# A change to a kernel

A Trainium2 kernel in raw Bass. Each change is traced through the code before it is run; then its result is given, and at the end why.

## The inputs

From the reference program:

~~~python
D_MODEL = 1024
BATCH = 1
SEQ = 256
DEPTH = 2
EPS = 1e-6
HEAD_DIM = 64
ROPE_THETA = 10000.0
BLOCK = 128
SWA_HEADS = 8
SWA_KV_HEADS = 2
SWA_WINDOW = BLOCK
DSA_HEADS = 8
DSA_KV_HEADS = 2
IDX_HEADS = 4
IDX_DIM = 64
DSA_TOPK = 256
RET_HEADS = 4
RET_KEY_DIM = 64
RET_VAL_DIM = 128
RET_CHUNK = 128
POOL_WINDOWS = (2, 4, 8, 16)
POOL_GROUP_DIM = 128
N_BRANCH = 4
BRANCH_WIDTH = 512
MEM_LEN = 256
X_HEADS = 4
X_HEAD_DIM = D_MODEL // X_HEADS
D_FF = (7 * D_MODEL) // 2
N_EXPERTS = 8
TOP_K = 2
IN_SIZES = (
    SWA_HEADS * HEAD_DIM, SWA_KV_HEADS * HEAD_DIM, SWA_KV_HEADS * HEAD_DIM,
    DSA_HEADS * HEAD_DIM, DSA_KV_HEADS * HEAD_DIM, DSA_KV_HEADS * HEAD_DIM,
    IDX_HEADS * IDX_DIM, IDX_DIM, IDX_HEADS,
    RET_HEADS * RET_KEY_DIM, RET_HEADS * RET_KEY_DIM, RET_HEADS * RET_VAL_DIM, RET_HEADS * RET_VAL_DIM,
    len(POOL_WINDOWS) * POOL_GROUP_DIM,
    N_BRANCH * D_MODEL,
)
D_IN = sum(IN_SIZES)
kernel_name = "hybrid_gated_parallel_mixer_block"
def setup_inputs(seed: int = 0) -> dict:
    key = jax.random.key(seed)
    ks = jax.random.split(key, 24)
    f32 = jnp.float32
    n_dense = (DEPTH + 1) // 2
    n_moe = DEPTH // 2
    n_pool = len(POOL_WINDOWS)
    xw = X_HEADS * X_HEAD_DIM
    def dense(k, shape, fan_in):
        return jax.random.normal(k, shape, f32) * (fan_in ** -0.5)
    def gain(k, shape, scale=0.02):
        return 1.0 + scale * jax.random.normal(k, shape, f32)
    return {
        "x": jax.random.normal(ks[0], (BATCH, SEQ, D_MODEL), f32),
        "mem": jax.random.normal(ks[1], (BATCH, MEM_LEN, D_MODEL), f32),
        "positions": jnp.arange(SEQ, dtype=jnp.int32)[None, :]
        + jax.random.randint(ks[2], (BATCH, 1), 0, 1024, dtype=jnp.int32),
        "norm_mix": gain(ks[3], (DEPTH, D_MODEL)),
        "w_in": dense(ks[4], (DEPTH, D_MODEL, D_IN), D_MODEL),
        "attn_sink": 0.5 * jax.random.normal(ks[5], (DEPTH, SWA_HEADS), f32),
        "w_branch": dense(ks[6], (DEPTH, N_BRANCH, BRANCH_WIDTH, D_MODEL), BRANCH_WIDTH),
        "w_out": dense(ks[7], (DEPTH, D_MODEL, D_MODEL), D_MODEL),
        "pool_w": dense(ks[8], (DEPTH, n_pool, POOL_GROUP_DIM, POOL_GROUP_DIM), POOL_GROUP_DIM),
        "pool_scale": gain(ks[9], (DEPTH, n_pool * POOL_GROUP_DIM), 0.1),
        "norm_cross": gain(ks[10], (DEPTH, D_MODEL)),
        "norm_mem": gain(ks[11], (DEPTH, D_MODEL)),
        "w_xq": dense(ks[12], (DEPTH, D_MODEL, xw), D_MODEL),
        "w_xkv": dense(ks[13], (DEPTH, D_MODEL, 2 * xw), D_MODEL),
        "w_xo": dense(ks[14], (DEPTH, xw, D_MODEL), xw),
        "norm_ffn": gain(ks[15], (DEPTH, D_MODEL)),
        "dense_w_gu": dense(ks[16], (n_dense, D_MODEL, 2 * D_FF), D_MODEL),
        "dense_w_down": dense(ks[17], (n_dense, D_FF, D_MODEL), D_FF),
        "router_w": dense(ks[18], (n_moe, D_MODEL, N_EXPERTS), D_MODEL),
        "moe_w_gu": dense(ks[19], (n_moe, N_EXPERTS, D_MODEL, 2 * D_FF), D_MODEL),
        "moe_w_down": dense(ks[20], (n_moe, N_EXPERTS, D_FF, D_MODEL), D_FF),
        "norm_final": gain(ks[21], (D_MODEL,)),
    }
def setup_inputs(seed=0):
    import zlib
    import numpy as np
    out = dict(_drawn_inputs(seed))
    spreads = {}
    factors = {'attn_sink': 4.372, 'norm_cross': 2.667, 'norm_final': 2.747}
    for name, (base, spread) in spreads.items():
        noise = np.random.default_rng([zlib.crc32(name.encode()), seed]).standard_normal(out[name].shape)
        drawn = base * np.exp(spread * noise) if base else spread * noise
        out[name] = __import__('jax').numpy.asarray(drawn.astype(out[name].dtype))
    for name, factor in factors.items():
        out[name] = (out[name] * factor).astype(out[name].dtype)
    return out
~~~

## The kernel

This version passes the check below. Parts that the changes do not touch are left out, as marked.

~~~python
import math
from contextlib import ExitStack
import numpy as np
import concourse.bass as bass
from concourse import mybir
F32 = mybir.dt.float32
F32R = mybir.dt.float32r
I32 = mybir.dt.int32
U32 = mybir.dt.uint32
ALU = mybir.AluOpType
ACT = mybir.ActivationFunctionType
AX = mybir.AxisListType
P = 128
# ... lines 14 to 29 left out
SLOTS = 6
CYCLE = 6
LEAD = 5
# ... lines 33 to 35 left out
UNIT = 512
XUNITS = 4
XW = [1024, 1024, 1024, 512]
# ... lines 39 to 47 left out
        for half in range(2):
# ... lines 49 to 69 left out
        self.sem, self.steps = sem, list(steps)
# ... lines 71 to 95 left out
def build(nc, x_in, mem_in, positions, norm_mix, w_in, attn_sink, w_branch, w_out, pool_w, pool_scale,
# ... lines 97 to 107 left out
    CH = {c.name: c for c in CHUNKS}
# ... lines 109 to 120 left out
    with ctx:
# ... lines 122 to 127 left out
        def sem(name):
            return ctx.enter_context(nc.semaphore(name))
# ... lines 130 to 134 left out
        raw, low_in_place = sb_shared("raw", [P, SLOTS, 4, UNIT], "low_in_place", [P, SLOTS, 4, UNIT])
        w_hi = sb("w_hi", [P, SLOTS, 4, UNIT], F32R)
# ... lines 137 to 164 left out
        eps_sb = sb("eps_sb", [P, 1])
# ... lines 166 to 182 left out
        rrt = sb("rrt", [P, NT, 4])
# ... lines 184 to 215 left out
        final_gain = raw[:, SLOTS - 1, 0:2, :].rearrange("p a n -> p (a n)")
# ... lines 217 to 233 left out
        gain_rows = area_b[0:72, 1024:1024 + P]
# ... lines 235 to 238 left out
        red2 = view(area_b, 256, NT, 32)
        over = view(area_b, 320, NT, 32)
        inv_freq = view(area_b, 384, 32)
        bank = [ctx.enter_context(nc.psum_tensor(f"bank{i}", [P, 512], F32)) for i in range(8)]
        def acc(c, t):
            return bank[2 * c.parity + t]
        def small(layer, name):
# ... lines 246 to 251 stand in the diff
        final_landed = sem("final_landed")
        stored = sem("stored")
        raw_landed = [sem(f"raw_landed{i}") for i in range(SLOTS)]
        kv_landed = [sem(f"kv_landed{i}") for i in range(2)]
        hi_done = sem("hi_done")
        lo_done = sem("lo_done")
        block_used = sem("block_used")
# ... lines 259 to 262 left out
        consts_ready = sem("consts_ready")
# ... lines 264 to 334 left out
        def number(b):
            return b[0] * CYCLE + b[1]
# ... lines 337 to 361 left out
        def chunk_source(name, i, layer):
            rows = slice(i * 512, (i + 1) * 512)
            def w1(a, lo, n):
                return a[layer, rows, lo:lo + n].rearrange("(k p) n -> p k n", p=P)
            if name == "kv":
                return w1(w_in, 512, 256)
            if name == "kv second":
                return w1(w_in, 1280, 256)
            starts = {"pu": (3396, 512), "idx": (1536, 324), "bq": (768, 512), "aq": (0, 512), "rqk": (1860, 512),
                      "rv": (2372, 512), "rg": (2884, 512)}
            if name in starts:
                return w1(w_in, *starts[name])
            if name.startswith("gate"):
                branch, half = "ABCD".index(name[4]), int(name[5])
                return w1(w_in, 3908 + branch * 1024 + half * 512, 512)
            if name.startswith("up"):
                branch, half = "ABCD".index(name[2]), int(name[3])
                return w_branch[layer, branch, :, half * 512:(half + 1) * 512].rearrange("(k p) n -> p k n", p=P)
            lo = int(name[-1]) * 512
            return w1({"out": w_out, "xkv": w_xkv, "xq": w_xq, "xo": w_xo}[name[:-1]], lo, 512)
# ... lines 382 to 385 left out
        def down_source(w, e, unit, half):
            return w[bass.ds(e, 1), bass.ds(unit * UNIT, UNIT), half * 512:(half + 1) * 512].rearrange(
                "a (k p) n -> p (a k) n", p=P)
        def expert_source(e, o):
            which, v, i = JOB[o]
            if which == "d":
                row = v * XW[0] + i * 2 * P
                return moe_w_down[0, bass.ds(e, 1), row:row + 2 * P, :].rearrange("a (k p) n -> p (a k) n", p=P)
# ... lines 394 to 410 left out
        def used_at(b):
            return number(b) + (1 + SLOTS)
# ... lines 413 to 429 left out
        def f32_of(ap):
            return ap.bitcast(F32)
        @block.sync
        def _(sp):
            def start(dst, src, landed=inputs_landed):
                sp.dma_start(dst, src).then_inc(landed, 16)
            def load_block(b, src, width=UNIT):
                sp.wait_ge(block_used, number(b) + 1)
                sp.dma_start(raw[:, slot(b), :, 0:width], src).then_inc(raw_landed[slot(b)], 16)
            def load_expert(e, o, base, after_use=False):
                b = (base, o)
                if after_use:
                    sp.wait_ge(block_used, number(b) + 1)
                else:
                    sp.wait_ge(lo_done, number(b) + 1)
                sp.dma_start(expert_raw(b).rearrange("p (k n) -> p k n", n=XW[JOB[o][1]] if JOB[o][0] != "d" else D),
                             expert_source(e, o)).then_inc(raw_landed[slot(b)], 16)
            def load_planned(n):
                layer, c, i = PLANNED[n]
                if layer == "dense":
                    which, u, j = c
                    if which == "d":
                        load_block((0, n), down_source(dense_w_down, 0, u, j))
                    else:
                        load_block((0, n), gu_source(dense_w_gu, 0, u, "gu".index(which), j))
                elif c.name == "kv":
                    load_block((0, n), chunk_source("kv", i, layer), 256)
# ... lines 457 to 469 stand in the diff
            load_planned(2)
            load_planned(3)
            start(tok[:, :, :], mem_in[0].rearrange("(t p) d -> p t d", p=P), mem_landed)
            start(rw[:, :, :], router_w[0].rearrange("(k p) e -> p k e", p=P))
            start(sink_sb[:, :, :], attn_sink.rearrange("(a l) h -> a l h", a=1).broadcast_to([P, DEPTH, 8]))
            start(pw[:, :, :], pool_w[0].rearrange("g c d -> c g d"), pool_w_landed)
            for n in range(4, LAYER_BLOCKS):
                load_planned(n)
            start(pw[:, :, :], pool_w[1].rearrange("g c d -> c g d"), pool_w_landed)
            for n in range(LAYER_BLOCKS, LAYER_BLOCKS + MIX_BLOCKS):
                load_planned(n)
# ... lines 481 to 483 left out
            for o in range(len(JOB)):
                load_expert(0, o, job_base(0), o < SLOTS)
# ... lines 486 to 503 left out
            for o in range(LEAD):
                sp.wait_ge(lo_done, number((job_base(n_more + E), o)) + 1)
                sp.sem_inc(raw_landed[o], 16)
            sp.wait_ge(lo_done, number((job_base(n_more + E), SLOTS - 1)) + 1)
# ... lines 508 to 514 left out
        def _(gp):
# ... lines 516 to 522 left out
            step(gp.memset(eps_sb[:, :], EPS))
# ... lines 524 to 527 left out
            gp.sem_inc(consts_ready, 1)
# ... lines 529 to 533 left out
            gp.sem_inc(consts_ready, 1)
# ... lines 535 to 561 left out
            gp.affine_select(out=mask_a[:, :], in_=mask_c[:, :], compare_op=ALU.is_ge, fill=NEG, base=-1,
                             pattern=[[1, T]], channel_multiplier=-1).then_inc(consts_ready, 1)
            def shape_decay():
# ... lines 565 to 569 left out
                gp.tensor_scalar(decay[:, :, :], decay[:, :, :], 0.125, None, ALU.mult).then_inc(consts_ready, 1)
# ... lines 571 to 600 left out
            gp.affine_select(out=triu, in_=ones, compare_op=ALU.is_gt, fill=0.0, base=0,
                             pattern=[[1, P]], channel_multiplier=-1).then_inc(consts_ready, 1)
# ... lines 603 to 630 left out
        def _(act):
            def hi(b, width=UNIT):
                act.wait_ge(raw_landed[slot(b)], landed_at(b))
                act.wait_ge(block_used, number(b) + 1)
                act.activation(w_hi[:, slot(b), :, 0:width], raw[:, slot(b), :, 0:width], ACT.Copy).then_inc(hi_done, 1)
            def expert_hi_of(b):
                act.wait_ge(raw_landed[slot(b)], landed_at(b))
                act.wait_ge(block_used, number(b) + 1)
                act.activation(expert_hi(b), expert_raw(b), ACT.Copy).then_inc(hi_done, 1)
            def hi_planned(n):
                if n >= len(PLANNED):
                    expert_hi_of((EXPERTS_BASE, n - len(PLANNED)))
                    return
                layer, c, i = PLANNED[n]
                if layer == "dense":
                    hi((0, n))
                    return
                if c.name == "kv":
                    act.wait_ge(kv_landed[i], (layer + 1) * 16)
                hi((0, n), c.n)
            def square_sum(src, junk, own, turn, step):
                act.activation(junk[:, 0, :], src[:, 0, :], ACT.Square, accum_out=ss[:, 0:1]).then_inc(own.sem, 1)
                act.wait_ge(own.sem, own.at(turn, step))
            def root_of_mean(own, other, turn, step):
                act.wait_ge(other.sem, other.at(turn, step))
                act.activation(rt[:, :], ss[:, :], ACT.Sqrt, bias=eps_sb[:, 0:1], scale=1.0 / D).then_inc(own.sem, 1)
# ... lines 657 to 672 left out
            def split_rows(layer, name, dst, t):
                act.wait_ge(small_full.sem, full_at(layer, name))
                act.activation(dst[:, :, t * P:(t + 1) * P],
                                         small(layer, name)[:, :].rearrange("p (k n) -> p k n", k=4), ACT.Copy).then_inc(act_hi.sem, 1)
            def split_pair(layer, name, dst, q):
                act.wait_ge(small_full.sem, full_at(layer, name))
                act.activation(dst[:, 0, 2 * q:2 * q + 2, :],
                                         small(layer, name)[:, :].rearrange("p (k n) -> p k n", k=2), ACT.Copy).then_inc(act_hi.sem, 1)
# ... lines 681 to 684 left out
            def copy_small(layer, name, dst, n):
                act.wait_ge(small_full.sem, full_at(layer, name))
                src = small(layer, name)[:, 0:n * P].rearrange("p (k n) -> p k n", k=n)
                act.activation(dst, src, ACT.Copy).then_inc(bank_sem(layer, name), 1)
            def evac(layer, c, dst, rs, func=ACT.Copy):
                act.wait_ge(block_used, chunk_at(layer, c.name))
# ... lines 691 to 725 left out
            def retention_sums(layer):
# ... lines 727 to 733 left out
                act.activation(rrt[:, :, :], rss[:, :, :], ACT.Sqrt, bias=eps_sb[:, 0:1], scale=1.0 / P).then_inc(ret_act.sem, 1)
# ... lines 735 to 745 left out
            def queries(layer, q):
                act.wait_ge(small_full.sem, full_at(layer, f"xq{q}"))
                act.activation(qT_x[:, 2 * q:2 * q + 2, :],
                               small(layer, f"xq{q}")[:, :].rearrange("p (k n) -> p k n", k=2), ACT.Copy).then_inc(bank_sem(layer, f"xq{q}"), 1)
            def first_layer_extras(name, i):
                if (name, i) == ("pu", 0):
                    act.wait_ge(consts_ready, 2)
# ... lines 753 to 755 left out
                elif (name, i) == ("pu", 1):
                    for q in range(4):
                        act.wait_ge(small_full.sem, full_at(0, f"w{q}"))
                        act.activation(memT[:, 2 * q:2 * q + 2, :], small(0, f"w{q}")[:, :].rearrange("p (k n) -> p k n", k=2),
                                       ACT.Copy).then_inc(bank_sem(0, f"w{q}"), 1)
# ... lines 761 to 768 left out
            def work(layer, name, i):
# ... lines 770 to 778 left out
                elif at == ("idx", 1):
                    if layer == 0:
                        act.wait_ge(trig_step, TRIG_SINES)
                    for j in range(2):
                        act.wait_ge(small_full.sem, full_at(layer, f"pool{j}"))
                        (act.activation(pooled_t[:, 2 * j:2 * j + 2, :],
                                               small(layer, f"pool{j}")[:, :].rearrange("p (g n) -> p g n", g=2), ACT.Copy)).then_inc(bank_sem(layer, f"pool{j}"), 1)
# ... lines 786 to 842 left out
                elif at == ("upA1", 0):
                    act.wait_ge(block_used, chunk_at(layer, "upA1"))
# ... lines 845 to 849 left out
                elif at == ("upB1", 0):
                    act.wait_ge(block_used, chunk_at(layer, "upB1"))
# ... lines 852 to 902 left out
            def router_rows(name, q):
                act.wait_ge(small_full.sem, full_at(1, name))
                for i, k in enumerate((2 * q, 2 * q + 1)):
                    ins = act.activation(feed_t[:, k, :], small(1, name)[:, i * T:(i + 1) * T], ACT.Copy,
                                         scale=gain_at(1, "ffn", k))
                ins.then_inc(bank_sem(1, name), 1)
            def dense_work(which, u, i):
# ... lines 910 to 913 left out
                if which == "g" and i == 1:
# ... lines 915 to 918 left out
                    act.wait_ge(block_used, used_at(dense_block("g", u, 1)))
# ... lines 920 to 929 left out
            def hidden_turned(u, first):
                act.wait_ge(dense_tr.sem, dense_tr.at(u, "tr"))
                for t in range(NT):
                    src = bank[first + t][:, :].rearrange("p (k n) -> p k n", k=4)
                    ins = act.activation(hidden_t(0, u)[:, :, t * P:(t + 1) * P], src, ACT.Copy)
                ins.then_inc(dense_hi.sem, 1)
            def expert_work(j, o, first):
                which, v, i = JOB[o]
                turn = j * XUNITS + v
                if which == "g" and last_piece(v, i):
                    act.wait_ge(block_used, used_at((job_base(j), o)))
# ... lines 941 to 947 left out
                elif first and (which, v, i) == ("d", 0, 1):
                    act.wait_ge(tables_full, 1)
                    act.activation(last_pick_t, bank[4][:, P:P + T].rearrange("p (t n) -> p t n", t=NT), ACT.Copy).then_inc(last_pick_turned, 1)
# ... lines 951 to 954 left out
                elif (which, v, i) == ("d", XUNITS - 1, 1):
                    gathered(j + 1, 1)
                    act.wait_ge(block_used, used_at((job_base(j), o)))
# ... lines 958 to 960 left out
                    act.activation(y_sb[:, 0:512], bank[6][:, :], ACT.Copy, scale=gate_now[:, 0:1])
                    act.activation(y_sb[:, 512:1024], bank[7][:, :], ACT.Copy, scale=gate_now[:, 0:1]).then_inc(y_copied.sem, 1)
            def expert_turned(turn, v):
                act.wait_ge(ffn_tr.sem, ffn_tr.at(turn, "tr"))
                for h in range(XW[v] // 512):
                    ins = act.activation(expert_hid_t(0, v)[:, 4 * h:4 * h + 4, :],
                                         bank[4 + h][:, :].rearrange("p (k n) -> p k n", k=4), ACT.Copy)
                ins.then_inc(ffn_hi.sem, 1)
            def gathered(j, i):
                act.wait_ge(gather_full.sem, gather_full.at(j, ("low", "high")[i]))
                for k in range(4):
                    ins = act.activation(stat0[:, 0, 4 * i + k, 0:P], bank[4 + i][:, k * P:(k + 1) * P], ACT.Copy,
                                         scale=gain_at(1, "ffn", 4 * i + k))
                ins.then_inc(gather_hi.sem, 1)
            def expert_job(j, first):
                for o in range(len(JOB)):
                    expert_work(j, o, first)
                    if first and JOB[o] == ("g", 0, 1):
# ... lines 979 to 993 stand in the diff
                    if layer == 0:
                        first_layer_extras(c.name, i)
                    if (layer, c.name, i) != (DEPTH - 1, "xo1", 1):
                        hi_planned(layer * LAYER_BLOCKS + c.numbers[i] + LEAD)
                if layer == 0:
                    for n, step in enumerate(DENSE):
                        dense_work(*step)
                        hi_planned(MIX_BLOCKS + n + LEAD)
            act.wait_ge(norm_dve.sem, norm_dve.at(1, "ffn inv"))
            act.activation(tok[:, 0, :], x[:, 0, :], ACT.Copy, scale=rs_ffn[:, 0:1])
            act.activation(tok[:, 1, :], x[:, 1, :], ACT.Copy, scale=rs_ffn[:, 1:2]).then_inc(tokens_act, 1)
            hi_planned(len(PLANNED) - 1 + LEAD)
# ... lines 1006 to 1016 left out
            act.activation(rt[:, :], ss[:, :], ACT.Sqrt, bias=eps_sb[:, 0:1], scale=1.0 / D).then_inc(ends_act.sem, 1)
        @block.vector
        def _(dve):
            def lo(b, width=UNIT):
                dve.wait_ge(hi_done, number(b) + 1)
                dve.tensor_tensor(in_place_lo(b)[:, :, 0:width], raw[:, slot(b), :, 0:width],
                                  f32_of(w_hi[:, slot(b), :, 0:width]), ALU.subtract).then_inc(lo_done, 1)
            def lo_planned(n):
                if n >= len(PLANNED):
                    return
                layer, c, i = PLANNED[n]
                lo((0, n), UNIT if layer == "dense" else c.n)
# ... lines 1029 to 1031 left out
            def expert_lo(b):
                dve.wait_ge(hi_done, number(b) + 1)
                dve.wait_ge(block_used, number(b) + (1 + SLOTS - EXPERT_LO))
                dve.tensor_tensor(expert_low(b), expert_raw(b), f32_of(expert_hi(b)), ALU.subtract).then_inc(lo_done, 1)
            def scale_of_rows(src, junk, rs, own, other, turn, pre):
                dve.scalar_tensor_tensor(out=junk[:, 1, :], in0=src[:, 1, :], scalar=1.0, in1=src[:, 1, :],
# ... lines 1038 to 1046 left out
            def angles():
                dve.wait_ge(inputs_landed, 3 * 16)
                dve.wait_ge(consts_ready, 2)
# ... lines 1050 to 1066 left out
            def split_gain(layer, name, dst, kind, q):
                dve.wait_ge(act_hi.sem, act_hi.at(layer, name))
                for i, k in enumerate((2 * q, 2 * q + 1)):
                    ins = dve.scalar_tensor_tensor(out=dst[:, 1, k, :], in0=small(layer, name)[:, i * T:(i + 1) * T],
                                                   scalar=gain_at(layer, kind, k), in1=f32_of(dst[:, 0, k, :]),
                                                   op0=ALU.mult, op1=ALU.subtract)
# ... lines 1073 to 1081 left out
            def split_rows(layer, name, k0, t):
                dve.wait_ge(act_hi.sem, act_hi.at(layer, name))
                cols = slice(t * P, (t + 1) * P)
                (dve.tensor_tensor(stat1[:, 1, k0:k0 + 4, cols],
                                          small(layer, name)[:, :].rearrange("p (k n) -> p k n", k=4),
                                          f32_of(stat1[:, 0, k0:k0 + 4, cols]), ALU.subtract)).then_inc(bank_sem(layer, name), 1)
            def split_pair(layer, name, dst, q):
                dve.wait_ge(act_hi.sem, act_hi.at(layer, name))
                (dve.tensor_tensor(dst[:, 1, 2 * q:2 * q + 2, :],
                                          small(layer, name)[:, :].rearrange("p (k n) -> p k n", k=2),
                                          f32_of(dst[:, 0, 2 * q:2 * q + 2, :]), ALU.subtract)).then_inc(bank_sem(layer, name), 1)
# ... lines 1093 to 1099 left out
            def rotate(layer, name):
                c = CH[name]
                n = ROPE_CHUNKS.index(name)
                dve.wait_ge(block_used, chunk_at(layer, name))
                if layer == 0 and n == 0:
                    dve.wait_ge(trig_step, TRIG_SINES)
                for t in range(NT):
                    if n:
                        dve.wait_ge(rope_add.sem, rope_add.at(layer, f"{ROPE_CHUNKS[n - 1]}{t}"))
                    src, scale = acc(c, t), rs_mix[:, t:t + 1]
# ... lines 1110 to 1162 left out
            def soft_start(layer, g):
# ... lines 1164 to 1188 left out
                if g[0] == "a":
# ... lines 1190 to 1193 left out
                    dve.tensor_tensor(sds[:, :], sink_sb[:, layer, :], sm[:, :], ALU.subtract).then_inc(sig.sem, 1)
# ... lines 1195 to 1215 left out
            def retention_decayed(layer):
                if layer == 0:
                    dve.wait_ge(consts_ready, 4)
# ... lines 1219 to 1223 left out
            def retention_normed(layer):
                dve.wait_ge(ret_act.sem, ret_act.at(layer, "root"))
                dve.reciprocal(rrs[:, :, :], rrt[:, :, :]).then_inc(ret_dve.sem, 1)
                dve.wait_ge(ret_dve.sem, ret_dve.at(layer, "inv"))
                dve.wait_ge(acc_free[CH["rg"].parity].sem, acc_free[CH["rg"].parity].at(layer, "rg"))
                for t in range(NT):
                    for h in range(4):
                        cols = slice(h * P, (h + 1) * P)
# ... lines 1232 to 1235 left out
            def gated(layer, name):
                branch, half, c = name[2], int(name[3]), CH[name]
                cols = slice(half * 512, (half + 1) * 512)
                dve.wait_ge(acc_free[CH[f"gate{branch}{half}"].parity].sem, acc_free[CH[f"gate{branch}{half}"].parity].at(layer, f"gate{branch}{half}"))
                dve.wait_ge(block_used, chunk_at(layer, name))
# ... lines 1241 to 1245 left out
                if branch != "D":
                    dve.tensor_tensor(merged[:, :, cols], merged[:, :, cols], gate[:, :, :], ALU.add).then_inc(up_added.sem, 1)
            def residual(layer, name):
                c, half = CH[name], int(name[-1])
                if (layer, name) != (DEPTH - 1, "xo1"):
                    dve.wait_ge(block_used, chunk_at(layer, name))
                for t in range(NT):
                    if (layer, name, t) == (DEPTH - 1, "xo1", 0):
                        dve.wait_ge(first_rows, 1)
                    elif (layer, name, t) == (DEPTH - 1, "xo1", 1):
                        dve.wait_ge(block_used, chunk_at(layer, name))
# ... lines 1257 to 1286 left out
            def work_of(layer, name, i):
# ... lines 1288 to 1307 left out
                elif at == ("aq", 0):
                    if layer == 0:
                        dve.wait_ge(consts_ready, 3)
# ... lines 1311 to 1435 left out
            def hidden_split(u, first):
                dve.wait_ge(dense_hi.sem, dense_hi.at(u, "hi"))
                for t in range(NT):
                    cols = slice(t * P, (t + 1) * P)
                    src = bank[first + t][:, :].rearrange("p (k n) -> p k n", k=4)
                    ins = dve.tensor_tensor(hidden_t(1, u)[:, :, cols], src, f32_of(hidden_t(0, u)[:, :, cols]), ALU.subtract)
                ins.then_inc(dense_lo.sem, 1)
            def dense_work(which, u, i):
# ... lines 1444 to 1450 left out
                if which == "u" and i == 1:
                    dve.wait_ge(dense_silu.sem, dense_silu.at(u, "silu"))
                    dve.wait_ge(block_used, used_at(dense_block("u", u, 1)))
# ... lines 1454 to 1459 left out
                if which == "d":
# ... lines 1461 to 1465 left out
                    dve.wait_ge(block_used, used_at(dense_block("d", u, i)))
# ... lines 1467 to 1470 left out
            def expert_work(j, o, first):
                which, v, i = JOB[o]
                turn = j * XUNITS + v
                if which == "u" and last_piece(v, i):
                    dve.wait_ge(ffn_silu.sem, ffn_silu.at(turn, "silu"))
                    dve.wait_ge(block_used, used_at((job_base(j), o)))
# ... lines 1477 to 1514 left out
            def gathered(j, i):
                dve.wait_ge(gather_hi.sem, gather_hi.at(j, ("low", "high")[i]))
                for k in range(4):
                    kt = 4 * i + k
# ... lines 1519 to 1534 left out
            row, last_at, last_job = rt_area[:, 252:256].rearrange("p (t k) -> p t k", t=NT), rt_area[:, 256:258], rt_area[:, 258:259]
            def route():
                made[0] = 0
                dve.wait_ge(route_full, 1)
                dve.wait_ge(consts_ready, 5)
# ... lines 1540 to 1570 left out
            def route_overfull():
# ... lines 1572 to 1575 left out
                step(dve.tensor_tensor(earlier, incl, over_e, ALU.subtract))
# ... lines 1577 to 1592 left out
            def route_jobs():
                step(dve.tensor_scalar(spill, place, float(P), None, ALU.is_ge))
                step(dve.scalar_tensor_tensor(out=place, in0=spill, scalar=-float(P), in1=place, op0=ALU.mult, op1=ALU.add))
                step(dve.scalar_tensor_tensor(out=extra, in0=extra, scalar=float(E), in1=expert, op0=ALU.add, op1=ALU.subtract))
# ... lines 1597 to 1600 left out
                step(dve.scalar_tensor_tensor(out=row, in0=the_job, scalar=float(P), in1=place, op0=ALU.mult, op1=ALU.add))
                step(dve.scalar_tensor_tensor(out=row, in0=row, scalar=float(P), in1=other, op0=ALU.add, op1=ALU.mult))
                step(dve.tensor_copy(token_row[:, :].rearrange("p (t k) -> p t k", t=NT), row))
# ... lines 1604 to 1637 left out
                        routing_left(o)
                    expert_lo((job_base(j), o + LOW_LEAD))
            dve.sem_inc(lo_done, SLOTS)
            dve.wait_ge(setup_full, 1)
            dve.tensor_copy(gains[:, :], bank[0][:, 0:72]).then_inc(setup_free, 1)
# ... lines 1643 to 1652 stand in the diff
                    work_of(layer, c.name, i)
                    lo_planned(layer * LAYER_BLOCKS + c.numbers[i] + LEAD)
                    if (layer, c.name, i) != (DEPTH - 1, "xo1", 1):
                        first_expert_lows(layer * LAYER_BLOCKS + c.numbers[i])
                if layer == 0:
                    for n, step_ in enumerate(DENSE):
                        dense_work(*step_)
                        lo_planned(MIX_BLOCKS + n + LEAD)
# ... lines 1661 to 1684 left out
        def _(pe):
            def product(dst, stationary, k, cols, b, low, kt, n, start, stop):
                x_hi, x_lo = stationary[:, 0, k, cols], stationary[:, 1, k, cols]
                wh, wl = w_hi[:, slot(b), kt, 0:n], low[:, kt, 0:n]
                pe.matmul(dst, x_hi, wh, start=start, stop=False)
# ... lines 1690 to 1705 stand in the diff
                    before = SMALL[layer][i - 4]
                    pe.wait_ge(bank_sem(layer, before), emptied_at(layer, before))
                return small(layer, name)
            def emptied(layer, name):
                pe.wait_ge(bank_sem(layer, name), emptied_at(layer, name))
            def released(layer, name):
                pe.wait_ge(acc_sem(CH[name]), released_at(layer, CH[name]))
            def transposes(layer, name, tiles):
                b = opened(layer, name)
                for i, src in enumerate(tiles):
                    ins = pe.transpose(b[:, i * P:(i + 1) * P], src, ident[:, :])
                ins.then_inc(small_full.sem, 1)
            def rows_t(layer, name, src, q):
                transposes(layer, name, [src[:, t, k * P:(k + 1) * P] for k in (2 * q, 2 * q + 1) for t in range(NT)])
            def scores_of(layer, g):
# ... lines 1721 to 1723 left out
                for i in range(0, banks, 2):
                    pair = [opened(layer, f"s_{g}_{i + r}") for r in range(2)]
                    for j in range(hn):
                        for r, b in enumerate(pair):
                            h = first_head(g, i + r) + j
                            rows = slice(r * 64, r * 64 + 64)
# ... lines 1730 to 1740 left out
            def outs_of(layer, g):
                t, which = int(g[1]), (0 if g[0] == "a" else 1)
                b = opened(layer, f"o_{g}")
                for i in range(max(0, 2 * (t + 1) - 4), 2 * (t + 1)):
                    emptied(layer, f"p_{g}_{i}")
# ... lines 1746 to 1750 left out
            def index_logits(layer, t):
                nk = P * (t + 1)
                pair = [opened(layer, name) for name in (("lg1a", "lg1b") if t else ("lg0a", "lg0b"))]
                for j in range(2):
                    for i, b in enumerate(pair):
                        rows = slice(i * 64, i * 64 + 64)
# ... lines 1757 to 1767 left out
            def pooled(layer):
                released(layer, "pu")
                if layer == 0:
                    pe.wait_ge(consts_ready, 3)
                for i in range(2):
                    b = opened(layer, f"pool{i}")
                    for j in range(2):
                        g, at = 2 * i + j, j * T
                        cols = slice(g * P, (g + 1) * P)
                        pe.matmul(b[:, at:at + P], pu_rv[:, 0, cols], pool_m0[:, g, 0:P], start=True, stop=True)
                        pe.matmul(b[:, at + P:at + T], pu_rv[:, 1, cols], pool_m1[:, g, :], start=True, stop=False)
                        ins = pe.matmul(b[:, at + P:at + P + 16], pu_rv[:, 0, cols], pool_m0[:, g, P:144],
                                        start=False, stop=True)
                    ins.then_inc(small_full.sem, 1)
            def pool_mixed(layer):
                pe.wait_ge(pool_w_landed, (layer + 1) * 16)
                for i in range(2):
                    b = opened(layer, f"pooly{i}")
                    emptied(layer, f"pool{i}")
# ... lines 1787 to 1802 left out
            def retention_outs(layer):
                released(layer, "rv")
                for t in range(NT):
                    b = opened(layer, f"ro{t}")
                    for h in range(4):
                        if t == 0:
                            emptied(layer, f"st{h}")
                        cols = slice(h * P, (h + 1) * P)
# ... lines 1811 to 1850 left out
            def mix_rows(half):
                pe.wait_ge(dense_acc.sem, dense_acc.at(UNITS - 1, f"half{half}"))
# ... lines 1853 to 1867 left out
            def after(layer, name, i):
# ... lines 1869 to 1906 left out
                elif at == ("upD1", 0):
                    outs_of(layer, "a1")
                    emptied(layer, "ro0")
                    emptied(layer, "ro1")
# ... lines 1911 to 1913 left out
                elif at == ("gateC0", 1):
                    emptied(layer, "o_a1")
# ... lines 1916 to 1926 left out
                elif at == ("gateA1", 1):
                    emptied(layer, "o_b1")
# ... lines 1929 to 1953 left out
                elif at == ("xq1", 1):
                    for name in ("xk0", "xk1", "xq0", "xq1"):
                        emptied(layer, name)
# ... lines 1957 to 1961 left out
                elif at == ("xkv2", 1):
                    cross_probs(layer, 0)
                    for name in ("xk2", "xk3", "xq2", "xq3"):
                        emptied(layer, name)
# ... lines 1966 to 1970 left out
            def router_products(half):
                if half == 0:
                    pe.wait_ge(inputs_landed, 3 * 16)
                    pe.wait_ge(consts_ready, 5)
                for k in range(4 * half, 4 * half + 4):
                    if k % 2 == 0:
                        emptied(1, f"f{k // 2}")
                    for t in range(NT):
                        ins = pe.matmul(bank[t][:, 0:8], feed_t[:, k, t * P:(t + 1) * P], rw[:, k, :],
                                        start=(k == 0), stop=(k == KD - 1))
                if half:
                    ins.then_inc(route_full, 1)
            def ready(layer, name, i):
# ... lines 1984 to 1989 stand in the diff
                    pe.wait_ge(mem_split.sem, mem_split.at(layer, "high" if i else "low"))
            def stationary_of(name):
                if name.startswith("up"):
                    return stat1, (0 if name[2] in "DA" else 4)
                if name.startswith("xkv") or name.startswith("xo"):
# ... lines 1995 to 2017 left out
            def dense_unit_block(which, u, i):
                b = dense_block(which, u, i)
                if which == "d":
                    if i == 0:
                        pe.wait_ge(dense_lo.sem, dense_lo.at(u, "lo"))
                    if u:
                        pe.wait_ge(dense_acc.sem, dense_acc.at(u - 1, f"half{i}"))
# ... lines 2025 to 2032 left out
                if u == 0 and which == "g":
                    emptied(0, "f3" if i else "f1")
# ... lines 2035 to 2041 left out
            def expert_products(b, dsts, stationary, k0, cols, ktiles, first, last):
                wh, wl = expert_hi(b), expert_low(b)
                for k in range(ktiles):
                    x_hi, x_lo = stationary[:, 0, k0 + k, cols], stationary[:, 1, k0 + k, cols]
                    for h, dst in enumerate(dsts):
                        at = slice((k * len(dsts) + h) * 512, (k * len(dsts) + h) * 512 + 512)
# ... lines 2048 to 2051 left out
                ins.then_inc(block_used, 1)
            def expert_block(j, o, first):
# ... lines 2054 to 2068 left out
                pe.wait_ge(lo_done, number(b) + (1 + SLOTS))
                if which == "d":
                    expert_products(b, [bank[6], bank[7]], stat1, 2 * i, slice((v % 2) * P, (v % 2) * P + P),
                                    2, v == 0 and i == 0, v == XUNITS - 1 and last_piece(v, i))
                else:
                    two, ktiles = 2 * "gu".index(which), KD // pieces(v)
                    expert_products(b, [bank[two + h] for h in range(XW[v] // 512)], stat0, ktiles * i, slice(0, P),
# ... lines 2076 to 2099 left out
            def gather(i):
                for k in range(4):
                    kt = 4 * i + k
                    for t in range(NT):
                        ins = pe.matmul(bank[4 + i][:, k * P:(k + 1) * P], tok[:, t, kt * P:(kt + 1) * P],
                                        pick[:, t, :], start=(t == 0), stop=(t == NT - 1))
                ins.then_inc(gather_full.sem, 1)
            def turn_gathered(i):
                for k in range(4):
                    kt = 4 * i + k
                    ins = pe.transpose(bank[4 + i][:, k * P:(k + 1) * P], got[:, kt * P:(kt + 1) * P], ident[:, :])
# ... lines 2111 to 2119 left out
            def scatter(t, first):
                for half in range(2):
                    ins = pe.matmul(bank[first + half][:, :], last_pick_t[:, t, :], y_sb[:, half * 512:(half + 1) * 512],
                                    start=True, stop=True)
                ins.then_inc(scatter_full, 1)
            def expert_job(j, first):
                for o in range(len(JOB)):
                    expert_block(j, o, first)
                    expert_after(j, o, first)
            pe.sem_inc(block_used, SLOTS)
# ... lines 2130 to 2137 stand in the diff
                for c, i in ORDER:
                    mix_block(layer, c, i)
                if layer == 0:
                    for step in DENSE:
                        dense_unit_block(*step)
            member = rt_area[:, 96:112].rearrange("p (t e) -> p t e", t=NT)
# ... lines 2144 to 2162 left out
_INS = ["x", "mem", "positions", "norm_mix", "w_in", "attn_sink", "w_branch", "w_out", "pool_w", "pool_scale",
        "norm_cross", "norm_mem", "w_xq", "w_xkv", "w_xo", "norm_ffn", "dense_w_gu", "dense_w_down", "router_w",
# ... lines 2165 to 2180 left out
~~~

## The check

Each version is built for the chip and then run in the instruction-level simulator with its race detector on. The run must end, and the outputs must be finite and agree with the reference within bounds. A version can fail by a data race, a semaphore race, a deadlock, NaN or inf, wrong values, a read of memory that it has not written, or a refusal by the build. The simulator fills memory that was never written with NaN and refuses most reads of bytes that still belong to an earlier tile.

## Change 1, to the kernel above

~~~diff
--- before.py
+++ after.py
@@ -246,6 +246,9 @@
             return bank[4 + small_bank[layer][name]]
         x_landed = sem("x_landed")
         gains_landed = sem("gains_landed")
+        first_landed = sem("first_landed")
+        first_hi = sem("first_hi")
+        first_lo = sem("first_lo")
         mem_landed = sem("mem_landed")
         inputs_landed = sem("inputs_landed")
         pool_w_landed = sem("pool_w_landed")
@@ -457,13 +460,12 @@
                     sp.dma_start(raw[:, n % SLOTS, :, 256:512], chunk_source("kv second", i, layer)).then_inc(kv_landed[i], 16)
                 else:
                     load_block((0, n), chunk_source(c.name, i, layer), c.n)
-            start(x[:, :, :], x_in[0].rearrange("(t p) d -> p t d", p=P), x_landed)
-            start(gain_rows[0:16, :], norm_mix.rearrange("l (k p) -> (l k) p", p=P), gains_landed)
-            start(gain_rows[16:32, :], norm_cross.rearrange("l (k p) -> (l k) p", p=P), gains_landed)
-            start(gain_rows[32:48, :], norm_mem.rearrange("l (k p) -> (l k) p", p=P), gains_landed)
-            start(gain_rows[48:64, :], norm_ffn.rearrange("l (k p) -> (l k) p", p=P), gains_landed)
-            start(gain_rows[64:72, :], pool_scale.rearrange("l (k p) -> (l k) p", p=P), gains_landed)
-            load_planned(0)
+            for half in range(2):
+                cols = slice(half * 512, (half + 1) * 512)
+                start(x[:, :, cols], x_in[0, :, cols].rearrange("(t p) d -> p t d", p=P), x_landed)
+            first_block = chunk_source("pu", 0, 0)
+            start(raw[:, 0, 0:2, :], first_block[:, 0:2, :], first_landed)
+            start(raw[:, 0, 2:4, :], first_block[:, 2:4, :], raw_landed[0])
             load_planned(1)
             sp.dma_start(pos_i[:, :], positions[0].rearrange("(t p) -> p t", p=P),
                          allow_slow_non_contiguous=True).then_inc(inputs_landed, 16)
@@ -979,15 +981,27 @@
                         act.wait_ge(route_dve, ROUTE_DIFF)
                         act.activation(rt_exp, rt_diff, ACT.Exp).then_inc(route_act, 1)
                     expert_hi_of((job_base(j), o + LEAD))
+            def first_block_hi():
+                act.wait_ge(first_landed, 16)
+                act.wait_ge(block_used, 1)
+                for kt in range(4):
+                    if kt == 2:
+                        act.wait_ge(raw_landed[0], 16)
+                    ins = act.activation(w_hi[:, 0, kt, :], raw[:, 0, kt, :], ACT.Copy)
+                    ins.then_inc(hi_done if kt == 3 else first_hi, 1)
+            for row, src, n in ((0, norm_mix, 16), (16, norm_cross, 16), (32, norm_mem, 16), (48, norm_ffn, 16), (64, pool_scale, 8)):
+                act.dma_start(gain_rows[row:row + n, :], src.rearrange("l (k p) -> (l k) p", p=P)).then_inc(gains_landed, 16)
+            act.wait_ge(consts_ready, 1)
+            act.activation(rrt[:, 0, 0:1], eps_sb[:, :], ACT.Copy)
             act.wait_ge(setup_free, 1)
             split_gain(0, "h0", stat0, "mix", 0)
             split_gain(0, "h1", stat0, "mix", 1)
-            hi_planned(0)
+            first_block_hi()
+            hi_planned(1)
             split_gain(0, "h2", stat0, "mix", 2)
             split_gain(0, "h3", stat0, "mix", 3)
-            for n in range(1, LEAD):
+            for n in range(2, LEAD):
                 hi_planned(n)
-            act.wait_ge(consts_ready, 1)
             for layer in range(DEPTH):
                 for c, i in ORDER:
                     work(layer, c.name, i)
@@ -1643,10 +1657,14 @@
             dve.wait_ge(setup_free, 1)
             split_gain(0, "h0", stat0, "mix", 0)
             split_gain(0, "h1", stat0, "mix", 1)
-            lo_planned(0)
+            for kt in range(4):
+                dve.wait_ge(hi_done if kt == 3 else first_hi, 1 if kt == 3 else kt + 1)
+                ins = dve.tensor_tensor(low_in_place[:, 0, kt, :], raw[:, 0, kt, :], f32_of(w_hi[:, 0, kt, :]), ALU.subtract)
+                ins.then_inc(lo_done if kt == 3 else first_lo, 1)
+            lo_planned(1)
             split_gain(0, "h2", stat0, "mix", 2)
             split_gain(0, "h3", stat0, "mix", 3)
-            for n in range(1, LEAD):
+            for n in range(2, LEAD):
                 lo_planned(n)
             for layer in range(DEPTH):
                 for c, i in ORDER:
@@ -1690,16 +1708,27 @@
                 pe.matmul(dst, x_hi, wl, start=False, stop=False)
                 return pe.matmul(dst, x_lo, wh, start=False, stop=stop)
             def consume(b, stationary, k0, dsts, n, first, last, low=in_place_lo, between=None, signal_rows=False):
-                pe.wait_ge(lo_done, number(b) + (1 + SLOTS))
+                opening = number(b) == 0
+                if not opening:
+                    pe.wait_ge(lo_done, number(b) + (1 + SLOTS))
                 for t, dst in enumerate(dsts):
                     if t and between is not None:
                         between()
                     for kt in range(4):
+                        if opening and t == 0:
+                            opening_piece(kt)
                         ins = product(dst[:, 0:n], stationary, k0 + kt, slice(t * P, (t + 1) * P), b, low(b), kt, n,
                                       first and kt == 0, last and kt == 3)
                     if t == 0 and signal_rows:
                         ins.then_inc(first_rows, 1)
                 ins.then_inc(block_used, 1)
+            def opening_piece(kt):
+                if kt % 2 == 0:
+                    emptied(0, f"h{kt // 2}")
+                if kt < 3:
+                    pe.wait_ge(first_lo, kt + 1)
+                else:
+                    pe.wait_ge(lo_done, 1 + SLOTS)
             def opened(layer, name):
                 i = SMALL[layer].index(name)
                 if i >= 4:
@@ -1984,6 +2013,8 @@
                 needs = {("pu", 0): "h1", ("pu", 1): "h3", ("upD0", 0): "pooly1", ("upC0", 0): "tC1", ("upA0", 0): "tA1",
                          ("upB0", 0): "tB1", ("out0", 0): "m1", ("out0", 1): "m3", ("xq0", 0): "c1", ("xq0", 1): "c3",
                          ("xo0", 0): "xt1", ("xo0", 1): "xt3"}
+                if (layer, name, i) == (0, "pu", 0):
+                    return
                 if (name, i) in needs:
                     emptied(layer, needs[name, i])
                 elif name == "xkv0":
@@ -2130,8 +2161,8 @@
             pe.wait_ge(consts_ready, 1)
             pe.wait_ge(gains_landed, 5 * 16)
             pe.transpose(bank[0][:, 0:72], gain_rows[0:72, :], ident[0:72, 0:72]).then_inc(setup_full, 1)
-            pe.wait_ge(x_landed, 16)
             for q in range(4):
+                pe.wait_ge(x_landed, 16 * (q // 2 + 1))
                 rows_t(0, f"h{q}", x, q)
             pe.wait_ge(setup_free, 1)
             for layer in range(DEPTH):
~~~

### Trace

1. The hunks in order.
 - Three new semaphores: `first_landed`, `first_hi`, `first_lo`.
 - SP: x goes as two column halves, both on `x_landed`. The five `gain_rows` DMAs leave SP. Block 0 is loaded as kt 0-1 (`first_landed`) and kt 2-3 (`raw_landed[0]`).
 - ACT: issues the five gain DMAs, waits `consts_ready` earlier, makes a one-column copy into `rrt`, splits block 0 into four activations, and moves block 1 ahead of h2/h3.
 - DVE: block 0's low part in four subtracts, block 1 ahead of h2/h3.
 - PE `consume`: block 0 waits piece by piece. `ready` returns early for (0, pu, 0). The x transposes wait 16 or 32 on `x_landed`.

2. Block 0 landing. Piece A writes `raw[:, 0, 0:2, :]` and posts 16 on `first_landed`; piece B writes `raw[:, 0, 2:4, :]` and posts 16 on `raw_landed[0]`. ACT waits `first_landed` 16 before kt 0 and `raw_landed[0]` 16 at kt 2. Each semaphore has one DMA in flight here, so 16 means that DMA's full arrival. `raw_landed[0]` receives 16 for block 0, as it did from `load_block`, so the later `landed_at` values of the slot are unmoved. The next load of slot 0 waits `block_used` for its own number. The dropped `block_used >= 1` on SP guarded a slot that no earlier block had used.

3. ACT to DVE. ACT's kt 0, 1, 2 raise `first_hi` to 1, 2, 3, and kt 3 raises `hi_done` to 1. DVE waits `first_hi` 1, 2, 3, then `hi_done` 1. `hi_planned(1)` raises `hi_done` to 2, and `lo((0, 1))` waits `number(b) + 1` = 2. Could the in-place subtract of kt 0 spoil ACT's read of kt 1? They touch different 512-column rows of `raw`, and DVE's kt write follows ACT's read of that same kt.

4. DVE to PE. `dve.sem_inc(lo_done, SLOTS)` gives 6; kt 0 to 2 raise `first_lo` to 3 and kt 3 makes `lo_done` 7. `opening_piece` waits `first_lo` 1, 2, 3, then `lo_done` `1 + SLOTS` = 7. Block 1 still waits 8 and gets it from the next DVE inc. For t = 1 all pieces have been waited for. The guard `number(b) == 0` meets only (0, 0), which is pu 0.

5. Does the early return in `ready` lose a wait? It was `emptied(0, "h1")`. `opening_piece` waits `h0` at kt 0 and `h1` at kt 2, and `rows_t` puts k = 0, 1 in h0 and k = 2, 3 in h1. The stationary tiles for kt 0-1 and 2-3 are therefore split before they are used.

6. Could the new order deadlock? PE performs the gain transpose and the four x transposes before its first `consume`. It waits `consts_ready` 1, `gains_landed` 80 and x. ACT issues the five gain DMAs ahead of its first wait, so `gains_landed` reaches 80 without depending on PE. ACT then waits `setup_free`, which DVE raises after PE's `setup_full`. h0 to h3 are opened without a predecessor, because `opened` only waits for i >= 4. `hi_planned(1)` needs `raw_landed[1]` and `block_used` 2, with 6 given at once. The chain has no cycle.

7. The warm-up `act.activation(rrt[:, 0, 0:1], eps_sb[:, :], ACT.Copy)`. `eps_sb` is [128, 1], and the destination has one column in a [128, 2, 4] tensor. The read follows the same `consts_ready` 1 that guarded ACT's `eps_sb` use before. The next printed writer of `rrt` is ACT's own root, and DVE reads after `ret_act`; that write comes later, behind ACT's own wait in `square_sum`, and replaces the column. The operand shapes agree.

8. Gain rows. Destinations are rows 0-15, 16-31, 32-47, 48-63 and 64-71, 72 in all. The only printed wait on `gains_landed` is for all five, 80, so completion order among them does not matter. A plain DMA from ACT is a legal HWDGE issue according to the skill's DMA page.

9. x. SP issues
 `start(x[:, :, cols], ..., x_landed)` for half 0 and half 1 back to back, with no wait between. Each adds 16, ending at 32. PE runs
 `pe.wait_ge(x_landed, 16 * (q // 2 + 1))`: q = 0 waits 16, q = 1 waits 16, q = 2 waits 32, q = 3 waits 32. For q = 0, `rows_t` reads k = 0, 1, columns 0-255; for q = 1, columns 256-511; for q = 2 and 3, columns 512-1023. The columns match the halves, provided that 16 means that half 0 has landed.

10. Does 16 mean that? Each half is [128, 2, 512] with slowest dimension 128, so it is spread over 16 SDMA engines and each engine posts +1 when its own share lands. With both halves in flight, ten posts of half 0 and six of half 1 also total 16, while shares of half 0 are missing. The Trainium skill's DMA page says exactly this under why a DMA increments its semaphore by 16: with two in-flight DMAs on one semaphore the wait can pass before the earlier has fully landed, and completion is not FIFO per issuing engine.

11. Does any other line close it? Before `rows_t`, PE waits `consts_ready`, `gains_landed` and nothing else that names x. `gains_landed` counts DMAs of a different queue, ACT's, and gives no order over x. SP waits nothing between the halves. So the first transposes can read columns of x that have not landed, and the wait for 16 can be met by increments of either DMA. The wait for 32 is the full total and is sound.

12. Comparison with the printed kernel's other semaphores. `inputs_landed` has three printed starts, pos, `rw` and sink, and even `angles`, which comes first, waits `3 * 16`. `kv_landed` and `pool_w_landed` are reused only with block waits between their loads. The `x_landed` 16 is the one printed wait on a partial sum of DMAs that are in flight together.

13. Weighing: the piecewise handoff of block 0 balances in every count, and the gain and warm-up moves hold. The partial wait on `x_landed` is left, and it comes at the start of the kernel on every run, as an ambiguity of the semaphore rather than of a late value. A detector that holds DMA completions unordered should report it as a semaphore race. What could spare it is a detector that takes one queue's DMAs as ordered.

Verdict before the run: it fails with a semaphore race (chance of passing: 21 in 100).

### Result

The version failed with a semaphore race.

~~~text
SemaphoreRace: PE (I-5277) waits for semaphore $100 x_landed >= 16, which can be met by SP (I-52) (incremented it to 16) and also by SP (I-53) (incremented it to 32): on hardware the wait may pass after either.
~~~

## Trying a fix

Steps 9 to 11 found this fault. In the message SP (I-52) and SP (I-53) are the two half starts of x, whose increments reach 16 and 32 on `x_landed`; PE (I-5277) is the wait at q = 0. Each half needs its own semaphore, so both loads stay in flight.

~~~diff
--- before.py
+++ after.py
@@ -246,4 +246,5 @@
             return bank[4 + small_bank[layer][name]]
         x_landed = sem("x_landed")
+        x_second_landed = sem("x_second_landed")
         gains_landed = sem("gains_landed")
         first_landed = sem("first_landed")
@@ -463,5 +464,5 @@
             for half in range(2):
                 cols = slice(half * 512, (half + 1) * 512)
-                start(x[:, :, cols], x_in[0, :, cols].rearrange("(t p) d -> p t d", p=P), x_landed)
+                start(x[:, :, cols], x_in[0, :, cols].rearrange("(t p) d -> p t d", p=P), (x_landed, x_second_landed)[half])
             first_block = chunk_source("pu", 0, 0)
             start(raw[:, 0, 0:2, :], first_block[:, 0:2, :], first_landed)
@@ -2163,5 +2164,5 @@
             pe.transpose(bank[0][:, 0:72], gain_rows[0:72, :], ident[0:72, 0:72]).then_inc(setup_full, 1)
             for q in range(4):
-                pe.wait_ge(x_landed, 16 * (q // 2 + 1))
+                pe.wait_ge((x_landed, x_second_landed)[q // 2], 16)
                 rows_t(0, f"h{q}", x, q)
             pe.wait_ge(setup_free, 1)
~~~

Each x semaphore now receives one increment of 16, the full count of its half, so q = 0 and 1 wait for columns 0-511 and q = 2 and 3 for 512-1023. The cost is one more semaphore. A left-out wait of 16 on `x_landed` would cover half 0 only, but ACT and DVE reach their layer work after h3, which PE turns after both halves. The block 0 handoff may still hide a fault, though its counts agree. Chance of passing: 85 in 100.

The patched version passed the check.

The run confirms the cure: each half of x counts on its own semaphore, both loads stay in flight and the split is kept; the patched version was not run on a chip. The cause's "the wait at q = 0" is surer than the message, whose `>= 16` fits q = 0 and q = 1 alike. The forecast names a left-out wait only as a possibility. The block 0 pieces and the warm-up copy were not tested alone.

## Why change 1 failed

The rule that decides is in the Trainium skill's DMA page: a DMA's 16 is made of +1 posts from engines that finish independently, so a part of the total of two DMAs in flight names neither.

On hardware the result could be wrong: `rows_t` for q = 0 and 1 could transpose columns 0-511 before they have all landed. Before the change a single DMA loaded x, so a wait of 16 meant all of it.

The trace in hindsight. Steps 9 to 11 decided it, and they hold. The result settles step 13's doubt whether the detector takes one queue's DMAs as ordered: it did not for these two halves. The pass of the patched version, which keeps the block 0 pieces, the gain DMAs on ACT and the warm-up copy, agrees with what steps 2 to 8 expect of them, in the simulator only. Step 12 compares only printed waits.

To carry over. When a load is split into several DMAs on one semaphore so that a consumer can start early, check for every wait that each increment it does not count is ordered after that wait, or after the increments that it counts. Where one is ordered after neither, wait for the sum of the DMAs or give each piece its own semaphore.
